# A change to a kernel

A Trainium2 kernel in Tile. Each change is traced through the code before it is run; then its result is given, and at the end why.

## The inputs

From the reference program:

~~~python
D_MODEL = 1024
BATCH = 1
SEQ = 2048
DEPTH = 1
D_MIX = D_MODEL
A_HEAD_DIM = 64
A_HEADS = (D_MIX // 2) // A_HEAD_DIM
A_WIDTH = A_HEADS * A_HEAD_DIM
DILATED_PATTERNS = ((128, 1), (512, 4), (2048, 16))
BLOCK = 128
B_HEADS = 8
QK_NOPE_DIM = 64
QK_ROPE_DIM = 32
V_HEAD_DIM = (D_MIX - A_WIDTH) // B_HEADS
B_WIDTH = B_HEADS * V_HEAD_DIM
Q_LORA_RANK = 256
KV_LORA_RANK = 128
ROPE_THETA = 10000.0
REL_BUCKETS = 32
REL_MAX_DISTANCE = 2048
EPS = 1e-6
IN_SPLITS = (A_WIDTH, A_WIDTH, A_WIDTH, A_WIDTH,
             Q_LORA_RANK, KV_LORA_RANK, QK_ROPE_DIM, B_WIDTH)
IN_COLS = sum(IN_SPLITS)
kernel_name = "hybrid_dilated_swa_mla_gated"
_drawn_inputs = setup_inputs
def setup_inputs(seed: int = 0) -> dict:
    key = jax.random.key(seed)
    ks = jax.random.split(key, 18)
    f32 = jnp.float32
    def nrm(k, shape, scale):
        return jax.random.normal(k, shape, f32) * scale
    def gain(k, shape):
        return 1.0 + 0.05 * jax.random.normal(k, shape, f32)
    x = jax.random.normal(ks[0], (BATCH, SEQ, D_MODEL), f32)
    offsets = jax.random.randint(ks[1], (BATCH, 1), 0, 1024, dtype=jnp.int32)
    positions = (jnp.arange(SEQ, dtype=jnp.int32)[None, :] + offsets).astype(jnp.int32)
    return {
        "x": x,
        "positions": positions,
        "rel_bias": nrm(ks[2], (REL_BUCKETS, A_HEADS), 0.1),
        "norm_gain": gain(ks[3], (DEPTH, D_MODEL)),
        "w_in": nrm(ks[4], (DEPTH, D_MODEL, IN_COLS), D_MODEL ** -0.5),
        "a_q_gain": gain(ks[5], (DEPTH, A_HEAD_DIM)),
        "a_k_gain": gain(ks[6], (DEPTH, A_HEAD_DIM)),
        "q_c_gain": gain(ks[7], (DEPTH, Q_LORA_RANK)),
        "w_uq": nrm(ks[8], (DEPTH, Q_LORA_RANK, B_HEADS * (QK_NOPE_DIM + QK_ROPE_DIM)), Q_LORA_RANK ** -0.5),
        "kv_c_gain": gain(ks[9], (DEPTH, KV_LORA_RANK)),
        "w_ukv": nrm(ks[10], (DEPTH, KV_LORA_RANK, B_HEADS * (QK_NOPE_DIM + V_HEAD_DIM)), KV_LORA_RANK ** -0.5),
        "qn_gain": gain(ks[11], (DEPTH, QK_NOPE_DIM)),
        "qr_gain": gain(ks[12], (DEPTH, QK_ROPE_DIM)),
        "kn_gain": gain(ks[13], (DEPTH, QK_NOPE_DIM)),
        "kr_gain": gain(ks[14], (DEPTH, QK_ROPE_DIM)),
        "w_out": nrm(ks[15], (DEPTH, D_MIX, D_MODEL), D_MIX ** -0.5),
    }
def setup_inputs(seed=0):
    import zlib
    import numpy as np
    out = dict(_drawn_inputs(seed))
    spreads = {}
    factors = {'rel_bias': 8.0,
     'norm_gain': 8.0,
     'a_q_gain': 8.0,
     'a_k_gain': 8.0,
     'q_c_gain': 8.0,
     'kv_c_gain': 8.0,
     'qn_gain': 8.0,
     'qr_gain': 8.0,
     'kn_gain': 8.0,
     'kr_gain': 8.0}
    for name, (base, spread) in spreads.items():
        noise = np.random.default_rng([zlib.crc32(name.encode()), seed]).standard_normal(out[name].shape)
        drawn = base * np.exp(spread * noise) if base else spread * noise
        out[name] = __import__('jax').numpy.asarray(drawn.astype(out[name].dtype))
    for name, factor in factors.items():
        out[name] = (out[name] * factor).astype(out[name].dtype)
    return out
~~~

## The kernel

This version passes the check below. Parts that the changes do not touch are left out, as marked.

~~~python
from contextlib import ExitStack
import numpy as np
import concourse.bass as bass
import concourse.tile as tile
from concourse import mybir
from concourse._compat import with_exitstack
import concourse._compat as _compat
def _warn_once_fixed(msg, *args, **kwargs):
    kwargs.pop("level", None)
    pass
_compat.warn_once_per_call_stack = _warn_once_fixed
_compat.log.warn_once_per_call_stack = _warn_once_fixed
# ... lines 13 to 57 left out
class Pipe:
    def __init__(self):
        self.live = []
    def add(self, stages):
        self.live.append(list(stages))
# ... lines 63 to 65 left out
        self.live = [u for u in self.live if u]
# ... lines 67 to 82 left out
def hybrid_kernel(ctx: ExitStack, tc: tile.TileContext, x, positions, rel_bias, norm_gain, w_in,
# ... lines 84 to 96 left out
    dr = ctx.enter_context(tc.tile_pool(name="dram", bufs=1, space=DRAM))
# ... lines 98 to 110 left out
    rD = [dr.tile([16, 128], F32, name=f"rD{i}") for i in range(16)]
# ... lines 112 to 145 left out
    def store(dst, src):
        deferred.append((clock[0] + 1, dst, src))
# ... lines 148 to 412 left out
    def unit_qk(key, b, p0, isq):
# ... lines 414 to 426 left out
        def s4():
# ... lines 428 to 433 left out
            if isq:
                act.activation(t[:, :, 0, :], tp[:, 0:2, :], AF.Copy, scale=gAcol)
                ends.append(lambda: dve.scalar_tensor_tensor(
# ... lines 437 to 440 left out
            else:
                act.activation(t[:, :, 0, :], tp[:, 0:2, :], AF.Copy)
                ends.append(lambda: dve.tensor_sub(t[:, :, 1, :], tp[:, 0:2, :], f32(t[:, :, 0, :])))
# ... lines 444 to 558 left out
    for i in range(3):
        misc.append(lambda i=i: (bias_oh(i + 1) if i < 2 else None, bias_mm(i)))
    misc += [idle, idle] + [lambda u=u, i=i: bias_rows(i, u) for u in range(8) for i in (0, 1)]
    misc.append(lambda: bias_rows(2))
# ... lines 563 to 568 left out
    late = []
    for gi, (half, nm) in enumerate(seq):
        key = (half, nm)
        units = []
        if nm[0] == "z":
            zi = int(nm[1])
            for c in (2 * half, 2 * half + 1):
                for j in range(2):
                    units.append(unit_z(key, j, c, 2 * zi + j))
        else:
            for b in range(8 * half, 8 * half + 8):
                if nm == "g0":
                    units.append(unit_g0(key, b))
                elif nm == "g1":
                    units.append(unit_g1(key, b))
                elif nm == "g2":
                    units.append(unit_g2(key, b))
                else:
                    units.append(unit_qk(key, b, 2 * int(nm[1]), nm[0] == "q"))
        nu = len(units)
        for i, unit in enumerate(units):
            if half == 1 and nm[0] == "z" and not (todo_bg or bg.live):
                late.append((gi, i, nu, unit))
# ... lines 592 to 673 left out
    late_n = len(late)
    for n, (gi, i, nu, unit) in enumerate(late):
        def f(n=n, gi=gi, i=i, unit=unit):
            clock[0] += 1
            flush()
            unit[0]()
            if n:
                late[n - 1][3][1]()
            for u in SPLIT4[i]:
                w_split(4 * gi + 4 + u)
        zsteps.append(f)
    zsteps.append(lambda: (late[-1][3][1](), flush(True)))
# ... lines 686 to 696 left out
    HD = [dict() for _ in range(8)]
# ... lines 698 to 885 left out
    def a_trans(h, w, m, u):
        H = HD[h]
        tp = psS.tile([128, 4, 128], F32, name="T", bufs=3)
        if w < 3:
            blocks = [(0, 0), (1, -1), (1, 0), (2, -1), (2, 0), (3, -1), (3, 0)]
            if w == 1 and m:
                blocks.append((0, -1))
# ... lines 893 to 908 left out
    def a_pv(h, w, m, u):
# ... lines 910 to 923 left out
        if u and w == 1 and m:
            todo.append((-1, 3, 1))
# ... lines 926 to 944 left out
    def a_den0(h):
        H = HD[h]
        H["e"] = expand8(H["den"][3], pool), spread(H["den"][2].rearrange("p r n -> p n r")[:, :, None, :].to_broadcast([128, 4, 4, 4]),
                            mid(R32b), "E32", pool)
    def a_den1(h):
        H = HD[h]
        e8, e2 = H["e"]
        c = H["c"] = psS.tile([128, 2, 256], F32, name="S", bufs=3)
        pe.matmul(c[:, 0, 0:16], e8, R8b, start=True, stop=False, skip_group_check=True)
        pe.matmul(c[:, 1, 0:64], L32b, e2, start=False, stop=True, skip_group_check=True)
    def a_den2(h):
        H = HD[h]
        c = H["c"]
        rd = H["rden"] = PA2.tile([128, 16], F32, name="rden", bufs=2)
        pick(rd.rearrange("p (n y) -> p n y", n=4), c[:, 1, 0:64], "p n y r -> p n y r",
             R32[:, None, None, :].to_broadcast([128, 4, 4, 4]))
        dve.tensor_tensor(rd, c[:, 0, 0:16], rd, op=OP.add)
        dve.tensor_tensor(rd, H["den"][1], rd, op=OP.add)
        dve.reciprocal(rd, rd)
    def a_shift(h):
        H = HD[h]
        H["bot"] = PA2.tile([64, S], F32, name="bot", bufs=1)
        sp.dma_start(H["bot"], H["acc"][64:128, :])
        H["g"] = PA2.tile([64, S], F32, name="gA_", bufs=1)
        sp.dma_start(H["g"], GD[h // 2][64 * (h % 2):64 * (h % 2) + 64, :])
    def a_rd0(h):
        tp = psS.tile([128, 4, 128], F32, name="T", bufs=3)
        pe.transpose(tp[0:16, 0, :], HD[h]["rden"], ident)
        rt = HD[h]["rt"] = PA2.tile([16, 128], F32, name="rtA", bufs=1)
        dve.tensor_copy(rt, tp[0:16, 0, :])
    def a_rd1(h, m):
        rb = HD[h]["rb", m] = PA2.tile([64, 512], F32, name="rbA", bufs=2)
        dst = rD[h][4 * m:4 * m + 4, :]
        act.dma_start(rb, bass.AP(tensor=dst.tensor, offset=dst.offset, ap=[[0, 64], [1, 512]]))
    def a_gate(h, m):
        g = HD[h]["g"][:, 512 * m:512 * m + 512]
        dve.tensor_tensor(g, HD[h]["rb", m], g, op=OP.mult)
    def a_sum(h, m):
        s = slice(512 * m, 512 * m + 512)
        o = HD[h]["bot"][:, s]
        pool.tensor_tensor(o, HD[h]["acc"][0:64, s], o, op=OP.add)
    def a_out(h, m):
        s = slice(512 * m, 512 * m + 512)
        o = HD[h]["bot"][:, s]
        pool.tensor_tensor(o, o, HD[h]["g"][:, s], op=OP.mult)
    def a_store(h):
        sp.dma_start(mixD[h], HD[h]["bot"])
    def seq_s(h):
        tiles = [(1, m, u) for m in range(4) for u in range(2)]
# ... lines 994 to 998 left out
        def do(f, f3, t):
            if t[0] == 3:
                f3(h, t[1])
            else:
                f(h, *t)
        for i in range(25):
            def f(i=i):
                if i in (4, 6, 12, 16):
                    q_turn(h, (4, 6, 12, 16).index(i))
                if i < 24:
                    do(s_tile, s_tile3, tiles[i])
                if i:
                    do(s_red, s_red3, tiles[i - 1])
            steps.append(f)
        if 0 < h < 7:
            steps.insert(18, lambda: a_loadq(h + 1))
            steps.insert(LDS, lambda: (a_loadb(h + 1), a_loadk(h + 1, 0), a_loadk(h + 1, 1)))
        for f in (m_fwd0, m_fwd1, m_fwd2, m_back1, m_back2):
            steps.append(lambda f=f: f(h))
            steps.append(idle)
        return steps
    def s_groups(h):
        tiles = [(1, m, u) for m in range(4) for u in range(2)]
        for m in range(4):
            tiles += [(2, m, u) for u in range(2)]
            if m % 2 == 0:
                tiles += [(3, 2 * m + u, None) for u in range(4)]
        out = []
        for g in range(8):
            def tile(i):
                if i in QT:
                    q_turn(h, QT.index(i))
                t = tiles[i]
                if t[0] == 3:
                    s_tile3(h, t[1])
                else:
                    s_tile(h, *t)
            def red(i):
                t = tiles[i]
                if t[0] == 3:
                    s_red3(h, t[1])
                else:
                    s_red(h, *t)
            def end(g=g):
                if g == 1 and h < 7:
                    a_turnb(h + 1)
                if g == 0 and h < 7:
                    a_loadb(h + 1)
                    a_loadk(h + 1, 0)
                    a_loadk(h + 1, 1)
                if g == 5 and h < 7:
                    a_loadq(h + 1)
                if g == 7:
                    m_fwd0(h)
            r = range(3 * g, 3 * g + 3)
            out.append(([lambda i=i: tile(i) for i in r], [lambda i=i: red(i) for i in r], end))
        return out
    UNITS = [((1, m, 0), (1, m, 1)) for m in range(4)] + [((2, m, 0), (2, m, 1), (3, m, 0)) for m in range(4)]
    def p_exps(h, i):
        out = []
        for w in ((1,) if i < 4 else (2, 3)):
            out += [lambda w=w, n=n: a_exp(h, w, i % 4, [n]) for n in range(4)]
        return out
    def p_pv(h, i):
        for t in UNITS[i]:
            a_pv(h, *t)
        m = i % 4
        a_acc(h, 1 if i < 4 else 3, m)
    def a_outt(h, m):
        H = HD[h]
        s = slice(512 * m, 512 * m + 512)
        o, g = H["bot"][:, s], H["g"][:, s]
        tp = psS.tile([128, 4, 128], F32, name="T", bufs=3)
        for d in range(4):
            pe.transpose(tp[:, d, :], H["rden"][:, 4 * m + d:4 * m + d + 1].to_broadcast([128, 128]), ident)
        dve.tensor_tensor(g, tp[0:64].rearrange("p a b -> p (a b)"), g, op=OP.mult)
        dve.tensor_tensor(o, H["acc"][0:64, s], o, op=OP.add)
        pool.tensor_tensor(o, o, g, op=OP.mult)
    def tail(h):
        if h > 5:
# ... lines 1079 to 1091 stand in the diff
    a_loadk(0, 0)
    a_loadk(0, 1)
    v_turn(2)
    v_turn(3)
    weave(zsteps[:ZC], seq_s(0))
    a_loadq(1)
    a_loadk(1, 0)
    a_loadk(1, 1)
    weave(zsteps[ZC:], [lambda w=w, m=m, n=n: a_exp(0, w, m, [n]) for w in (1, 2) for m in range(4) for n in range(4)])
    ST["psz"].close()
    ST["pz"].close()
    PA2 = pool_of("pa2", "right")
    psO = pool_of("pso", "right", PSUM)
    a_loadb(1)
    a_turnb(1)
    a_loadv(0, 1)
    a_loadv(0, 2)
    a_loadv(0, 3)
    HB = [dict() for _ in range(8)]
    PB0 = PB2 = PO1 = PO2 = None
    WO, MX = {}, {}
    def o_raw(k):
        return (PO1 if k < 4 else PO2).tile([128, D], F32, name="oraw", bufs=1 if k < 4 else 2)
    def o_w(k):
        p = PO1 if k < 4 else PO2
        hi = p.tile([128, D], F32R, name=f"woh{k}")
        lo = p.tile([128, D], F32R, name=f"wol{k}")
        r = o_raw(k)
        sp.dma_start(r, w_out[:, k, :])
        act.activation(hi, r, AF.Copy)
        pool.tensor_sub(lo, r, f32(hi))
        WO[k] = hi, lo
    def o_mix(c, k):
        if c == 0 and k < 3:
            hi = PO1.tile([128, 512], F32R, name=f"mh{k}")
            lo = PO1.tile([128, 512], F32R, name=f"ml{k}")
        else:
            hi = PO2.tile([128, 512], F32R, name="mh", bufs=MXB)
            lo = PO2.tile([128, 512], F32R, name="ml", bufs=MXB)
        r = PO1.tile([128, 512], F32, name="mraw1") if c == 0 and k < 3 else PO2.tile([128, 512], F32, name="mraw", bufs=2)
        for e in range(2):
            sp.dma_start(r[64 * e:64 * e + 64, :], mixD[2 * k + e][:, 512 * c:512 * c + 512])
        dve.tensor_scalar(hi, r, 0.5, None, op0=OP.mult)
        dve.scalar_tensor_tensor(lo, r, 0.5, f32(hi), op0=OP.mult, op1=OP.subtract)
        MX[c, k] = hi, lo
    def o_mm(b, k):
        c, o = divmod(b, 4)
        if k == 0:
            XO[b] = PO2.tile([128, D], F32, name="xo", bufs=4)
            sp.dma_start(XO[b], xv[b])
            PSO[b] = [psX.tile([128, 512], F32, name="po", bufs=8) for _ in range(2)]
        lh, ll = (t[:, o * 128:(o + 1) * 128] for t in MX[c, k])
        for u in range(2):
            s = slice(512 * u, 512 * u + 512)
            mm3(PSO[b][u], lh, ll, WO[k][0][:, s], WO[k][1][:, s], k == 0, k == 7)
    def o_end(b):
        for u in range(2):
            s = slice(512 * u, 512 * u + 512)
            dve.tensor_tensor(XO[b][:, s], PSO[b][u], XO[b][:, s], op=OP.add)
            sp.dma_start(yv[b][:, :, s], XO[b][:, s])
    XO, PSO = {}, {}
    def b_raw(h, which, u):
        H = HB[h]
        r = PB0.tile([96, 512], F32, name="qkraw", bufs=3)
        c = slice(512 * u, 512 * u + 512)
        sp.dma_start(r[0:64], (kN if which == "k" else qN)[h, :, c])
        sp.dma_start(r[64:96], kR[:, c] if which == "k" else qR[h, :, c])
        H["raw", which, u] = r
    def b_split(h, which, u):
        H = HB[h]
        if u == 0:
            p = PB2 if h % 2 else PB0
            H[which, "h"] = p.tile([96, S], F32R, name=which + "Bh", bufs=1)
            H[which, "l"] = p.tile([96, S], F32R, name=which + "Bl", bufs=1)
        rv = H.pop(("raw", which, u))
        hi, lo = (H[which, t][:, 512 * u:512 * u + 512] for t in "hl")
        pool.tensor_scalar(hi, rv, 1.0, None, op0=OP.mult)
        pool.tensor_sub(lo, rv, f32(hi))
    def b_loadv(h):
        H = HB[h]
# ... lines 1172 to 1180 left out
    def b_s(h, c, d, pc):
# ... lines 1182 to 1186 left out
        if pc % 2 == 0:
# ... lines 1188 to 1195 left out
            H["P", c, d].append(p)
# ... lines 1197 to 1222 left out
    def b_t(h, c, j):
        H = HB[h]
        d0 = max(0, j - 4 * c)
        tp = psS.tile([128, 4, 128], F32, name="T", bufs=3)
        for d in range(d0, 4):
            pe.transpose(tp[:, d, :], p_part(h, c, d, 128 * j, 128), ident)
        pt = PX.tile([128, 4, 128], F32, name="ptB", bufs=NPT)
        if EVB[(h * 5 + c * 3 + j) % len(EVB)]:
            dve.tensor_copy(pt[:, d0:, :], tp[:, d0:, :])
        else:
            act.activation(pt[:, d0:, :], tp[:, d0:, :], AF.Copy)
        if (c, j) == (0, 1):
            pool.memset(pt[:, 0, :], 0.0)
            d0 = 0
        H["pt", c, j] = pt, d0
    def b_pv(h, c, j):
        H = HB[h]
        if j == 0:
            H["O", c] = psO.tile([128, 4, 128], F32, name="O", bufs=2)
        V, o = H["V"], H["O", c]
        for e in range(2):
            pt, d0 = H.pop(("pt", c, j + e))
            pe.matmul(o[64 * e:64 * e + 64, d0:, :], V[:, j + e, :], pt[:, d0:, :], start=(j == 0),
                      stop=(j == 4 * c + 2), skip_group_check=True)
    def b_den0(h, c):
        H = HB[h]
        rd = H["rd"] = PX.tile([128, 4], F32, name="rdB", bufs=2)
        den = H["den", c]
        if c > 1:
            dve.tensor_tensor(rd, den[:, 0, :], den[:, 1, :], op=OP.add)
            dve.reciprocal(rd, rd)
        else:
            dve.reciprocal(rd, den[:, 0, :])
    def b_den1(h, c):
        H = HB[h]
        rd = H["rd"]
        tp = H["tpd"] = psS.tile([128, 4, 128], F32, name="T", bufs=3)
        if (h, c) != (7, 3):
            pe.transpose(tp[0:4, 0, :], rd, ident)
            rt = PX.tile([4, 128], F32, name="rtB", bufs=1)
            dve.tensor_copy(rt, tp[0:4, 0, :])
            dst = rD[8 + h][4 * c:4 * c + 4, :]
            sp.dma_start(dst, rt)
            rb = H["rb"] = PB2.tile([64, 512], F32, name="rbB", bufs=2)
            sp.dma_start(rb, bass.AP(tensor=dst.tensor, offset=dst.offset, ap=[[0, 64], [1, 512]]))
        else:
            for d in range(4):
                pe.transpose(tp[:, d, :], rd[:, d:d + 1].to_broadcast([128, 128]), ident)
    def b_out(h, c):
        H = HB[h]
        via = (h, c) != (7, 3)
        tp, rb = H["tpd"], H.get("rb")
        o = H["O", c]
        ob = PB2.tile([64, 4, 128], F32, name="obB", bufs=1)
        act.activation(ob, o[64:128], AF.Copy)
        dve.tensor_tensor(ob, o[0:64], ob, op=OP.add)
        gv = H["g"][:, 512 * c:512 * c + 512].rearrange("p (d q) -> p d q", d=4)
        if via:
            pool.tensor_tensor(gv, ob, gv, op=OP.mult)
            pool.tensor_tensor(gv, rb.rearrange("p (d q) -> p d q", d=4), gv, op=OP.mult)
        else:
            dve.tensor_tensor(gv, tp[0:64], gv, op=OP.mult)
            pool.tensor_tensor(gv, ob, gv, op=OP.mult)
        if (h, c) == (7, 3):
            sp.dma_start(mixD[15], H["g"])
    def b_pre(h):
        ws = [(w, u) for w in "kq" for u in range(4)] if h else [(w, u) for u in range(4) for w in "kq"]
        out = []
        for i, (w, u) in enumerate(ws):
            def f(i=i, w=w, u=u):
                for j in (range(3) if i == 0 else (i + 2,)):
                    if j < 8:
                        b_raw(h, *ws[j])
                b_split(h, w, u)
            out.append(f)
        return out
    def b_blocks_s(h, c):
        out = []
        for d in range(4):
            for pc in range(c + 1):
                def f(d=d, pc=pc):
                    b_s(h, c, d, pc)
                    if pc == c:
                        b_exp(h, c, d)
                out.append(f)
        return out
    def b_blocks_p(h, c):
# ... lines 1310 to 1323 stand in the diff
        return out
    def b_close(h, c):
        b_pv(h, c, 4 * c + 2)
        b_out(h, c)
    def b_side_s(h):
        side = {}
        if h < 7:
            for i, f in enumerate(b_pre(h + 1)):
                side.setdefault((12 if h else SIDE0) + 2 * i, []).append(f)
            side.setdefault(29 if h else 37, []).append(lambda: b_loadv(h + 1))
            side.setdefault(31 if h else 38, []).append(lambda: b_loadg(h + 1))
        return side
    groups = [f for h in range(1, 8) for f in s_groups(h)]
    mstep = {}
    for h in range(1, 8):
        mstep[8 * h - SLEAD + 1] = lambda h=h: (m_fwd1(h), m_fwd2(h))
        mstep[8 * h - SLEAD + 2] = lambda h=h: (m_back1(h), m_back2(h))
    units = [(h, i) for h in range(8) for i in range(8)]
    E = mybir.EngineType
    with tc.manual_schedule(engines={E.PE, E.DVE, E.Activation, E.Pool, E.SP}):
        gn = 0
        for n, (h, i) in enumerate(units):
            want = min(2 * n + 2 if n < SLEAD else n + SLEAD + 1, 56)
            now, gn = groups[gn:want], want
            tiles = [f for g in now for f in g[0]]
            reds = [f for g in now for f in g[1]]
            exps = p_exps(*units[n + XLEAD]) if n + XLEAD < 64 else []
            ne, nt, nr = len(exps), len(UNITS[i]), len(now)
            k = len(tiles) // 2 if nr == 2 else len(tiles)
            for f in tiles[:k]:
                f()
            for f in exps[:ne // 3]:
                f()
            for f in reds[:k - nr]:
                f()
            for j, t in enumerate(UNITS[i]):
                a_trans(h, *t)
                a_evac(h, *t)
                if j == 0:
                    for f in reds[k - nr:k]:
                        f()
                lo, hi = (ne // 3 + (ne - ne // 3) * x // nt for x in (j, j + 1))
                for f in exps[lo:hi]:
                    f()
            for f in tiles[k:]:
# ... lines 1369 to 1386 stand in the diff
                a_loadv(h, 2)
                a_loadv(h, 3)
            if n + SLEAD == 55:
                ST["pas"].close()
                PX = pool_of("px", "left")
                zero = PX.tile([128, 1], F32, name="zero")
                dve.memset(zero, 0.0)
                TRI = PX.tile([128, 512], F32, name="TRI")
                sp.dma_start(TRI, ctri)
                PB0 = pool_of("pb0", "left")
                pre, s0, s1 = b_pre(0), b_blocks_s(0, 0), b_blocks_s(0, 1)
                early = pre[:4] + s0 + pre[4:6] + s1[:4] + pre[6:] + [lambda: b_loadv(0)] + s1[4:]
            if n + SLEAD > 56:
                for f in early[:2]:
                    f()
                early = early[2:]
        p_pv(7, 7)
        ends = [f for k in sorted(tail(7)) for f in tail(7)[k]]
        for f in early + ends[:4]:
            f()
        first = [f for _, f in b_blocks_p(0, 0)]
        more = first + b_blocks_s(0, 2)
        for f in more[:8]:
            f()
        weave(ends[4:], more[8:])
    ST["pa2"].close()
    if dbg == "pA":
        return dict(mixA=mixD[:8])
    PB2 = pool_of("pb2", "right")
    for n, shape, k, dt in (("obB", [64, 4, 128], 1, F32),
                            ("Ph", [128, 512], 8, F32), ("Pr", [128, 1024], 4, F32)):
        PB2.tile(shape, dt, name=n, bufs=k)
    b_loadg(0)
    b_den1(0, 0)
    s_all = [f for h in range(8) for c in range(4) for f in b_blocks_s(h, c)]
    p_all = [(h, c, j, f) for h in range(8) for c in range(4) for j, f in b_blocks_p(h, c)]
    side = {}
    for h in range(7):
        for k, fs in b_side_s(h).items():
            side[40 * h + k] = fs
    late = [f for k in range(4) for f in (lambda k=k: o_w(k), lambda k=k: o_mix(0, k))][:7]
    ns = 24
    with tc.manual_schedule(engines={mybir.EngineType.PE}):
        for i, (h, c, j, f) in enumerate(p_all):
            if i < 2:
                continue
            while ns < min(2 * i + LAG, len(s_all)):
                for g in side.get(ns, ()):
                    g()
                s_all[ns]()
                ns += 1
            f()
            if h and (c, j) == (0, 2):
                act.dma_start(mixD[7 + h], HB[h - 1]["g"])
            if (h, c, j) == (7, 0, 0):
                ST["pb0"].close()
                PO1 = pool_of("po1", "left")
            if h == 7 and late:
                late.pop(0)()
        b_close(7, 3)
    ST["pb2"].close()
    ST["pso"].close()
    ST["pss"].close()
    if dbg == "pB":
        return dict(mixA=mixD[:8], mixB=mixD[8:])
    PO2 = pool_of("po2", "right")
    psX = pool_of("psx", "left", PSUM)
    o_mix(0, 3)
    for k in range(4, 8):
        o_w(k)
        o_mix(0, k)
    for k in range(4):
        for b in range(4):
            o_mm(b, k)
    for b in range(4):
        for k in range(4, 8):
            o_mm(b, k)
        o_end(b)
        o_mix(1, 2 * b)
        o_mix(1, 2 * b + 1)
# ... lines 1467 to 1506 left out
def kernel(**inputs):
# ... lines 1508 to 1515 left out
    for name in _INS + _CONSTS:
        a = _np.ascontiguousarray(inputs[name] if name in inputs else consts[name])
        arrays[f"in_{name}_dram"] = a
        args.append(nc.dram_tensor(f"in_{name}_dram", a.shape, _mybir.dt.from_np(a.dtype), kind="ExternalInput").ap())
    for i, (shape, dtype) in enumerate(_OUTS):
        dt = _mybir.dt.from_np(_np.dtype(dtype))
        args.append(nc.dram_tensor(f"out_{i}_dram", shape, dt, kind="ExternalOutput").ap())
# ... lines 1523 to 1527 left out
~~~

## The check

Each version is built for the chip and then run in the instruction-level simulator with its race detector on. The run must end, and the outputs must be finite and agree with the reference within bounds. A version can fail by a data race, a semaphore race, a deadlock, NaN or inf, wrong values, a read of memory that it has not written, or a refusal by the build. The simulator fills memory that was never written with NaN and refuses most reads of bytes that still belong to an earlier tile. Tile gives a tile its slot at its first write; tiles of one tag take their slots in the order in which the code first writes them, while other ready work may be reordered; a deadlock over slots is found when the kernel is built.

## Change 1, to the kernel above

~~~diff
--- before.py
+++ after.py
@@ -1079,13 +1079,16 @@
             return {0: [lambda: a_den0(h)], 1: [lambda: a_den1(h), lambda: a_den2(h)], 3: [lambda: a_shift(h)],
                     5: [lambda: a_outt(h, 0)], 6: [lambda: a_outt(h, 1)],
                     7: [lambda: a_outt(h, 2), lambda: a_outt(h, 3), lambda: a_store(h)]}
-        return {0: [lambda: a_den0(h)], 1: [lambda: a_den1(h), lambda: a_den2(h)], 2: [lambda: a_rd0(h)],
-                3: [lambda: act.dma_start(rD[h], HD[h]["rt"]), lambda: a_shift(h)],
-                5: [lambda: a_rd1(h, 0), lambda: a_rd1(h, 1), lambda: a_sum(h, 0), lambda: a_sum(h, 1)],
-                6: [lambda: a_gate(h, 0), lambda: a_gate(h, 1), lambda: a_sum(h, 2), lambda: a_sum(h, 3)],
-                7: [lambda: a_out(h, 0), lambda: a_out(h, 1), lambda: a_rd1(h, 2), lambda: a_rd1(h, 3)],
-                8: [lambda: a_gate(h, 2), lambda: a_gate(h, 3)], 9: [lambda: a_out(h, 2), lambda: a_out(h, 3)],
-                10: [lambda: a_store(h)]}
+        out = {0: [lambda: a_den0(h)], 1: [lambda: a_den1(h), lambda: a_den2(h)], 2: [lambda: a_rd0(h)],
+               3: [lambda: act.dma_start(rD[h], HD[h]["rt"])], 4: [lambda: a_shift(h)],
+               5: [lambda: a_rd1(h, 0), lambda: a_rd1(h, 1)], 6: [lambda: a_sum(h, 0), lambda: a_sum(h, 1)],
+               7: [lambda: a_gate(h, 0), lambda: a_gate(h, 1), lambda: a_sum(h, 2), lambda: a_sum(h, 3)],
+               8: [lambda: a_rd1(h, 2), lambda: a_rd1(h, 3), lambda: a_out(h, 0), lambda: a_out(h, 1)]}
+        k = 9 if h == 5 else 10
+        out[k] = [lambda: a_gate(h, 2), lambda: a_gate(h, 3)]
+        out[k + 1] = [lambda: a_out(h, 2), lambda: a_out(h, 3)]
+        out.setdefault(k + 1 if h == 5 else 12, []).append(lambda: a_store(h))
+        return out
     a_loadb(0)
     a_turnb(0)
     a_loadq(0)
@@ -1310,14 +1313,14 @@
         out = []
         for j in range(0, 4 * c + 4, 2):
             def f(j=j):
+                if j == 0:
+                    b_den0(h, c)
+                b_t(h, c, j)
+                b_t(h, c, j + 1)
                 if j:
                     b_pv(h, c, j - 2)
                 elif (h, c) != (0, 0):
                     b_close(*((h, c - 1) if c else (h - 1, 3)))
-                if j == 0:
-                    b_den0(h, c)
-                b_t(h, c, j)
-                b_t(h, c, j + 1)
                 if j == (2 if (h, c) != (7, 3) else 14) and (h, c) != (0, 0):
                     b_den1(h, c)
             out.append((j, f))
@@ -1369,18 +1372,24 @@
                 f()
             for f in reds[k:]:
                 f()
+            if n in mstep:
+                mstep[n]()
+            late = []
+            for g in (h - 2, h - 1):
+                if g >= 0:
+                    for f in tail(g).get(n - 8 * g - 8, ()):
+                        if n - 8 * g - 8 == 1:
+                            f()
+                        else:
+                            late.append(f)
             if n:
                 p_pv(*units[n - 1])
             if "b3" in HD[h]:
                 HD[h].pop("b3")()
             for g in now:
                 g[2]()
-            if n in mstep:
-                mstep[n]()
-            for g in (h - 2, h - 1):
-                if g >= 0:
-                    for f in tail(g).get(n - 8 * g - 8, ()):
-                        f()
+            for f in late:
+                f()
             if i == 5 and h < 7:
                 a_loadv(h + 1, 1)
             if i == 1 and h:
~~~

### Trace

1. The diff, in order.
 - Hunk 1, `tail(h)` for h ≤ 5. `a_shift` moves 3→4, and `a_sum` 0,1 moves 5→6. `a_gate` 0,1 and `a_sum` 2,3 move 6→7. `a_out` 0,1 and `a_rd1` 2,3 move to 8. The second half lands at 10, 11 and 12, or at 9 and 10 for h == 5. Tags: `bot`, `gA_`, `rtA` (bufs=1), `rbA`, `rden` (bufs=2), `acc`; DRAM `rD[h]` and `mixD[h]`.
 - Hunk 2, `b_blocks_p`. `b_den0` and two `b_t` now precede `b_pv`/`b_close`. Tags: `T` (3), `ptB` (NPT), `rdB` (2), `O` (2).
 - Hunk 3, main loop. `mstep[n]()` and the tail stage numbered 1 go before `p_pv`. Other tail stages are held in a list `late` and run after the `g[2]()` ends.

2. Hunk 1, are all stages reached? The stage is `n - 8 * g - 8`, with n = 8h+i and g in (h-2, h-1). That gives i for g = h-1 and 8+i for g = h-2, so 0..15. For g = 5 stage 10 is n = 58 (h = 7, i = 2). For g = 4 stage 12 is n = 52 (h = 6, i = 4). All stages run. In the h == 5 case, `out[10]` holds two `a_out` lambdas and `setdefault(10, []).append` puts `a_store` after them. Otherwise key 12 is new.

3. Can `bot` and `gA_`, with one slot each, be claimed by the next head before the last use? Head g+1 runs `a_shift` at its stage 4, which is stage 12 of g, the same n as `a_store(g)`. The loop `for g in (h - 2, h - 1)` appends the older head first, so `late` runs `a_store(g)` and then `a_shift(g+1)`. The last `a_out` reading `gA_` was at stage 11. Heads 6 and 7 use stage 3: head 6's shift is stage 11 of head 5, whose store is at stage 10. Head 7's shift is at its stage 3, run in `ends`; head 6 stored at its stage 7. No slot is claimed ahead of a later-coded reader.

4. `rbA`, two slots. `a_rd1` 0,1 at stage 5 are read by the gates at 7. `a_rd1` 2,3 at 8 come after those gates and are read at 10 (9 for head 5). The next head's pair comes at stage 13. `rtA` is written at 2 and sent at 3; the following head writes it at stage 10. `rD[h]` is written at 3 and read at 5 and 8, the same order as before. Each read still follows its producer.

5. `acc` is now read at stages 6 and 7. Its allocation is in lines left out. Head g+1 starts its `acc` in `p_pv` at stage 1, before even the old stage-3 `a_shift` of g read its own, with every engine in manual order. Hence at least two buffers exist in the passing code. Head g+2 starts at stage 9, after stage 7. Closed.

6. The values: `a_sum` reads `bot` after its DMA (4 before 6). `a_gate` scales `g` before `a_out` multiplies (7 before 8, 10 before 11, 9 before 10). `a_sum` 0..3 are all before the matching `a_out`. The arithmetic is the same.

7. Hunk 2: does `b_pv` still find its tiles? For c = 1: f(0) does `b_t` 0,1 and closes the previous chunk; f(2) does `b_t` 2,3 then `b_pv(0)` popping 0,1; f(4) and f(6) likewise, up to `b_pv(4)`; the next f(0) closes with `b_pv(6)`. Keys `("pt", c, j)` carry c, so early tiles of the new chunk do not overwrite old ones. At a head change the dictionary differs. Last trip: (7,3) f(14) makes 14,15, runs `b_pv(12)`, then `b_den1`; afterwards `b_close(7, 3)` runs `b_pv(14)`.

8. Up to four `ptB` tiles are now live, and NPT is in lines left out. Does a small NPT deadlock? Suppose NPT = 2. The evacuation of j waits on `b_pv(j-2)`. On PE, transposes j and j+1 come first and need only two of three `T` slots, both free once the earlier evacuations are done. PE then reaches `b_pv(j-2)`, which reads tiles already evacuated, and the slots free. Nothing ahead of that `b_pv` on PE waits for the blocked evacuation. The same holds in the all-engine manual region for `b_blocks_p(0, 0)`: f(0) makes 0,1; f(2) makes 2,3 and then runs `b_pv(0)`. The cost is time only. With NPT ≥ 4 there is no stall.

9. Is `H["rd"]` or `H["rb"]` overwritten early? `b_den0(h, c)` now precedes `b_close` of c-1, but `b_out` reads `rb`, `tpd`, `O` and `g`, not `rd`. `b_den1(h, c-1)` already ran at j = 2 of that chunk, and `b_den1(0, 0)` runs before trip i = 2. `O` is still allocated at f(2), after the previous close in f(0).

10. The pool closings: at (7,0,0) `ST["pb0"].close()` follows all of f, including `b_close(6, 3)`. `mixD[7+h]` is stored after (0,2), past that close. P tiles and V are consumed in the same trip f as before. Unchanged.

11. Hunk 3: does the name `late` break the closures in `zsteps`, which read `late[n - 1]` and `late[-1]` at call time? Both `weave` calls on `zsteps` come before this loop, and the passing code also rebinds `late` further on. The later list is built anew before its use.

12. Stage 1 before `p_pv`: `a_den1` needs `H["e"]` from stage 0, one n earlier. `a_den2` reads `c`, made just before, and `den`, already complete. `rden` has two slots. All `S` tiles of the step have had their reds by then.

13. `mstep` before the ends: `m_fwd0(h)` is in the end of group 8h-1, run at n = 8h-1-SLEAD in the steady region, while `mstep` is at 8h-SLEAD+1, two trips later. In the doubled start, group 7 runs at n = 3 and head 1's `mstep` at 9-SLEAD, later when SLEAD ≤ 5. SLEAD is in lines left out. With SLEAD = 4 the drain of `early` (two per trip from n = 53, 22 places) just covers its 21 entries, consistent with a small value. The following `m_back` trip keeps its order after `m_fwd`.

14. Weighing. No printed line gives a fault. The riskiest accesses are the single-slot `bot`/`gA_` handover at stage 12, closed by older-head-first order, and the extra live `ptB` tiles, closed by PE reaching `b_pv` without needing the blocked evacuation. What remains is the unseen SLEAD and the contents of the `m_` helpers. The forecast is that the version passes.

Verdict before the run: it passes the check (chance of passing: 87 in 100).

### Result

The version passed the check.

## Why change 1 passed

A near version deadlocked:

~~~text
DeadlockException: Deadlock detected!
Tile bot_9815 (needed by I-9816, InstDMACopy from kernel.py::967) is waiting for a slot of tag 'bot' (without tag= or offset=, a tile's tag is its name) of pool 'pa2' (bufs=1); all of that tag's slots are held by bot_9276.
If the tiles on a line above must be live at the same time, raise bufs= for their tag or give some of them another tag.
  line 1530, in kernel: with _tile.TileContext(nc, schedule_with_timeline_sim=True) as tc:
~~~

From that version to this one:

~~~diff
--- before.py
+++ after.py
@@ -1080,12 +1080,14 @@
                     5: [lambda: a_outt(h, 0)], 6: [lambda: a_outt(h, 1)],
                     7: [lambda: a_outt(h, 2), lambda: a_outt(h, 3), lambda: a_store(h)]}
-        return {0: [lambda: a_den0(h)], 1: [lambda: a_den1(h), lambda: a_den2(h)], 2: [lambda: a_rd0(h)],
-                3: [lambda: act.dma_start(rD[h], HD[h]["rt"]), lambda: a_shift(h)],
-                5: [lambda: a_rd1(h, 0), lambda: a_rd1(h, 1), lambda: a_sum(h, 0), lambda: a_sum(h, 1)],
-                6: [lambda: a_sum(h, 2), lambda: a_sum(h, 3)],
-                7: [lambda: a_gate(h, 0), lambda: a_gate(h, 1)],
-                8: [lambda: a_rd1(h, 2), lambda: a_rd1(h, 3), lambda: a_out(h, 0), lambda: a_out(h, 1)],
-                10: [lambda: a_gate(h, 2), lambda: a_gate(h, 3)], 11: [lambda: a_out(h, 2), lambda: a_out(h, 3)],
-                12: [lambda: a_store(h)]}
+        out = {0: [lambda: a_den0(h)], 1: [lambda: a_den1(h), lambda: a_den2(h)], 2: [lambda: a_rd0(h)],
+               3: [lambda: act.dma_start(rD[h], HD[h]["rt"])], 4: [lambda: a_shift(h)],
+               5: [lambda: a_rd1(h, 0), lambda: a_rd1(h, 1)], 6: [lambda: a_sum(h, 0), lambda: a_sum(h, 1)],
+               7: [lambda: a_gate(h, 0), lambda: a_gate(h, 1), lambda: a_sum(h, 2), lambda: a_sum(h, 3)],
+               8: [lambda: a_rd1(h, 2), lambda: a_rd1(h, 3), lambda: a_out(h, 0), lambda: a_out(h, 1)]}
+        k = 9 if h == 5 else 10
+        out[k] = [lambda: a_gate(h, 2), lambda: a_gate(h, 3)]
+        out[k + 1] = [lambda: a_out(h, 2), lambda: a_out(h, 3)]
+        out.setdefault(k + 1 if h == 5 else 12, []).append(lambda: a_store(h))
+        return out
     a_loadb(0)
     a_turnb(0)
~~~

The easiest break is the handover of `bot`, allocated in `a_shift` with `bufs=1` and last read by `a_store`. Both issue their DMA on `sp`, and the loop sits under `tc.manual_schedule` with `E.SP` in its engine set. Head g+1 at stage s meets head g at stage s+8.

In the near version `a_shift` was at stage 3 and `a_store` at stage 12. Head g+1's shift therefore came at head g's stage 11, one trip before the store that frees the slot. The shift's DMA waits for the slot, and the releasing store stands behind it on SP. The message says this: `bot_9815`, needed by an `InstDMACopy`, waits while `bot_9276` holds the only slot. It names no heads; likely the pair is a head and its successor.

Here `4: [lambda: a_shift(h)]` moves the claim to head g's stage 12. There `for g in (h - 2, h - 1)` puts the older head's `a_store` into `late` first. Heads 6 and 7 keep the shift at stage 3. Head 6's claim meets head 5's stage 11, so `k = 9 if h == 5 else 10` puts head 5's store at stage 10. The starting kernel stored at 10 and shifted at 3, which is stage 11.

The deciding rule comes from the code's one slot and order, confirmed by the message.

On a chip. No chip run of this version is shown, and a pass in the simulator leaves that open.

The trace in hindsight. Step 3 decided it: it paired stage 4 of the next head with stage 12 of the older one, used the older-head-first loop, and checked the `h == 5` exception against head 6. The recounts hold: n = 58 and n = 52 in step 2, stage 13 for the next `rbA` pair, 22 places for 21 `early` entries at SLEAD = 4. Steps 5, 8 and 13 rest partly on left-out lines: the `acc` buffers, `NPT`, `SLEAD` and the `m_` helpers. The pass settles that the unseen values suffice in the simulator, without showing what they are. Step 8's case of two `ptB` slots is not run as a separate version.

To carry over. When the stages of a per-head pipeline are moved, check each one-slot tag by setting the next head's first write against the older head's last read, trip by trip and in code order within a trip, and include the heads that use a different stage table.
